# A change to a kernel

A Trainium2 kernel in raw Bass. Each change is traced through the code before it is run; then its result is given, and at the end why.

## The inputs

From the reference program:

~~~python
D_MODEL = 1024
BATCH = 1
SEQ = 256
DEPTH = 2
CONV_W = D_MODEL // 4
CONV_WIDTH = 31
DIFF_HEADS = 4
DIFF_HD = D_MODEL // 16
DIFF_VD = 2 * DIFF_HD
DN_HEADS = 4
DN_HD = D_MODEL // 16
DN_CONV = 5
DN_CHUNK = 64
Q_BLOCK = 128
ROPE_THETA = 10000.0
MIX_WIDTH = CONV_W + DIFF_HEADS * DIFF_VD + DN_HEADS * DN_HD
D_FF = 11 * D_MODEL // 4
N_EXPERTS = 8
TOP_K = 2
D_FF_EXPERT = 7 * D_MODEL // 2
N_DENSE = (DEPTH + 1) // 2
N_MOE = DEPTH // 2
DEEPNORM_ALPHA = (2 * DEPTH) ** 0.25
DEEPNORM_BETA = (8 * DEPTH) ** -0.25
LN_EPS = 1e-5
PROJ_SIZES = (2 * CONV_W,
              DIFF_HEADS * 2 * DIFF_HD,
              DIFF_HEADS * 2 * DIFF_HD,
              DIFF_HEADS * DIFF_VD,
              3 * DN_HEADS * DN_HD,
              DN_HEADS * DN_HD,
              2 * DN_HEADS,
              2 * DN_HEADS)
PROJ_DIM = sum(PROJ_SIZES)
DEPTH_2 = 1
GRID_W = 64
N_HEADS = 8
N_KV_HEADS = 2
HEAD_DIM = 64
GQA_GROUP = N_HEADS // N_KV_HEADS
LRU_BLOCKS = 8
LRU_C = 8.0
def setup_inputs(seed=0):
    out = dict(first_inputs(seed))
    for name, value in second_inputs(seed + 1).items():
        if name != "x":
            out[name + "_2"] = value
    return out
def setup_inputs(seed=0):
    import zlib
    import numpy as np
    out = dict(_drawn_inputs(seed))
    spreads = {}
    factors = {'conv_dw_b': 2.954,
     'conv_ln_g': 5.244,
     'conv_ln_b': 4.141,
     'diff_subln_g': 4.656,
     'dn_norm_g': 8.0,
     'norm1_g_2': 3.325,
     'q_norm_g_2': 25.804,
     'k_norm_g_2': 29.026,
     'ba_f_2': 64.0,
     'bx_f_2': 33.913,
     'ba_b_2': 64.0,
     'bx_b_2': 46.804,
     'norm2_g_2': 14.404,
     'up_conv_b_2': 29.499,
     'final_g_2': 7.941,
     'lru_conv_b_2': 7.78}
    for name, (base, spread) in spreads.items():
        noise = np.random.default_rng([zlib.crc32(name.encode()), seed]).standard_normal(out[name].shape)
        drawn = base * np.exp(spread * noise) if base else spread * noise
        out[name] = __import__('jax').numpy.asarray(drawn.astype(out[name].dtype))
    for name, factor in factors.items():
        out[name] = (out[name] * factor).astype(out[name].dtype)
    return out
~~~

## The kernel

This version passes the check below. Parts that the changes do not touch are left out, as marked.

~~~python
from contextlib import ExitStack
import numpy as np
import concourse.bass as bass
from concourse import mybir
F32 = mybir.dt.float32
F32R = mybir.dt.float32r
ALU = mybir.AluOpType
ACT = mybir.ActivationFunctionType
AX = mybir.AxisListType.X
D = 1024
DC = 8
SLOT = 4096
# ... lines 13 to 71 left out
    def __init__(self, sem, per, base=0):
        self.sem, self.per, self.base = sem, per, base
    def __call__(self, rnd=0, i=-1):
        return self.sem, self.base + rnd * self.per + (i + 1 if i >= 0 else self.per)
class Chain:
    def __init__(self, e, sem):
        self.e, self.sem, self.n = e, sem, 0
# ... lines 79 to 82 left out
    def until(self, n):
        self.e.wait_ge(self.sem, n)
    def wait(self, back=0):
        if self.n > back:
            self.e.wait_ge(self.sem, self.n - back)
class Banks:
# ... lines 89 to 93 left out
        for sem, v in self.emptied.pop(b, ()):
            self.e.wait_ge(sem, v)
        return b
    def until(self, b, *signals):
        self.emptied[b] = signals
# ... lines 99 to 119 left out
def bc(ap, shape):
    return ap.to_broadcast(shape)
# ... lines 122 to 148 left out
    out, use, n = [], 0, len(widths)
# ... lines 150 to 163 left out
ROOT = {n: i for i, n in enumerate([f"{n}{l}" for l in range(2) for n in ("ss", "ssq", "r8", "ln_a", "ln_b")] +
# ... lines 165 to 183 left out
def two_blocks(nc, a):
    ctx = ExitStack()
    with ctx:
# ... lines 187 to 194 left out
        bank = [ctx.enter_context(nc.psum_tensor(f"bank{i}", [128, 512], F32)) for i in range(8)]
# ... lines 196 to 235 left out
        id4 = bc(ident[:, None, :], [128, 4, 128])
        XTf = flat(XT)
        acc = view(XTf, 2, 1024)
        A = Views(arena)
        mixT = A(8, 256)
        dn, dnr, zs = A(6, 256), A(2, 768), A(2, 256)
        bz, gz, tmp = A(2, 8), A(2, 8), A(6, 16)
        kq, ss = A(4, 256), A(2, 8)
# ... lines 244 to 262 left out
        A = Views(arena)
        rw, lg, w8 = A(8, 8), A(2, 8), A(8, 2, 8)
        A = Views(arena)
# ... lines 266 to 270 left out
        TH = [A(4, 256), A(4, 256)]
# ... lines 272 to 297 left out
        dn_turn, dnr_act, dnr_dve = sig("dn_turn", 4), sig("dnr_act", 2), sig("dnr_dve", 2)
        sq_out, ss_out = sig("sq_out", 2), sig("ss_out", 1)
        q_rows, q_dve, q_act = sig("q_rows", 2), sig("q_dve", 1), sig("q_act", 1)
        kq_unit, kq_turn, kq_out = sig("kq_unit", 2), sig("kq_turn", 2), sig("kq_out", 2)
# ... lines 302 to 335 left out
        r_diff, r_sel, flag_out = later(cv_taps, 2, 1), later(cv_var, 2, 1), later(ss_out, 2, 1)
# ... lines 337 to 345 left out
        gelu_out, lru_i, lru_th = later(sg_out, 2, 2), later(eg_out, 2, 8), later(dnr_act, 2, 2)
        lru_a, lru_rt = later(kq_out, 2, 2), later(bz_copy, 2, 2)
        s2_exp, s2_aT, mix_att2 = later(s_exp, 2, 8), later(s_aT, 2, 8), later(mix_att, 2, 2)
        l_abs, l_out, kv2_out = later(g_abs, 2, 1), later(lam_out, 2, 1), later(gz_in, 2, 2)
        q2_rot, xc_out, lru_sq, mix_lru = later(rot_out, 2, 2), later(dn_conv, 2, 4), later(cx_out, 2, 2), later(cv_mid, 2, 1)
# ... lines 351 to 440 left out
        def pe(e):
# ... lines 442 to 464 left out
            def mixer_front(l):
# ... lines 466 to 500 left out
                for t in range(2):
                    e.wait_ge(*kq_unit(l, t))
                    turn(bank[5 + t], [dnr[:, t, tok(j)] for j in range(4)]).then_inc(kq_turn.sem)
            def mixer_attention(l, done):
                B = Banks(e, (4, 5, 6))
                at = MIX[l]
                def rows_in_parts(n, rows, taken):
                    e.wait_ge(*ring_in(n))
                    w = slot(n)
                    for t in range(2):
# ... lines 511 to 514 left out
                        B.until(b, taken[t](l))
                        yield
                def rotary():
                    yield
                    for t in range(2):
# ... lines 520 to 522 left out
                        for h in range(2):
                            b = B.take()
                            turn(bank[b], [qkr[:, t, tok(4 * h + j)] for j in range(4)]).then_inc(qk_turn.sem)
                            B.until(b, qk_out(l, 2 * t + h))
# ... lines 527 to 535 left out
                def scores(n):
# ... lines 537 to 544 left out
                    B.until(b, s_exp(l, n))
                def turn_mix(n):
                    b = B.take()
                    e.wait_ge(*s_mix(l, n))
                    turn(bank[b], [E[:, n % 2, tok(j)] for j in range(2)]).then_inc(s_turn.sem)
                    B.until(b, s_aT(l, n))
                def out(n):
                    h = n // 2
                    b = B.take()
                    e.wait_ge(*s_aT(l, n))
                    sums(bank[b][:, 0:128], [(aT[:, n % 2, tok(j)], vr[:, j, tok(h)]) for j in range(2)]).then_inc(att.sem)
                    B.until(b, att_y(l, n))
                for i in range(10):
                    if i < 8:
                        scores(i)
                    yield
                    if 1 <= i < 9:
                        turn_mix(i - 1)
                    yield
                    if i >= 2:
                        out(i - 2)
                    yield
                for _ in range(3):
                    yield
                for t in range(2):
                    b = B.take()
                    e.wait_ge(*y_norm(l, t))
                    turn(bank[b], [yr[:, t, tok(j)] for j in range(4)]).then_inc(y_turn.sem)
                    B.until(b, mix_att(l, t))
                    yield
                e.wait_ge(*mix_cv(l))
                e.wait_ge(*mix_att(l))
                for s in range(2):
                    e.wait_ge(*ring_in(at + 6 + s))
                    w = slot(at + 6 + s)
                    for t in range(2):
                        while s + t == 2 and "delta" not in done:
                            yield
                        b = 4 + 2 * s + t
                        for q in range(6):
                            e.matmul(bank[b][:, :], mixT[:, q, tok(t)], w[:, q, :], start=q == 0, stop=False)
                            if q % 3 == 2:
                                yield
            def mixer_conv(l):
                for _ in range(2):
                    yield
                e.wait_ge(*cv_taps(l))
                sums(bank[7][:, 0:256], [(C("mean256"), cc_[:, j, :]) for j in range(2)]).then_inc(cv_sum.sem)
                yield
                yield
                e.wait_ge(*cv_sq(l))
                sums(bank[7][:, 0:256], [(C("mean256"), sg[:, j, :]) for j in range(2)]).then_inc(cv_sum.sem)
                yield
                yield
                yield
                e.wait_ge(s_pw, 16 * (l + 1))
                e.wait_ge(*cv_silu(l))
                sums(bank[7][:, 0:256], [(pw[:, j, 0:128], cc_[:, j, :]) for j in range(2)])
                sums(bank[7][:, 256:512], [(pw[:, j, 128:256], cc_[:, j, :]) for j in range(2)]).then_inc(cv_sum.sem)
            def mixer_delta(l, done):
                B = Banks(e, (0, 1, 2, 3))
                def heads(b):
                    return view(bank[b][:, :], 4, 128)
                def kT(h, t):
                    p = 64 * (h % 2)
                    return kq[p:p + 64, 2 + h // 2, tok(t)]
                def qT(h, t):
                    p = 64 * (h % 2)
                    return kq[p:p + 64, h // 2, tok(t)]
                def each(b, f, hs=range(4)):
                    last = None
                    for h in hs:
                        last = e.matmul(heads(b)[:, h, :], *f(h), start=True, stop=True)
                    return last
                def begin(step):
                    for dr in range(2):
                        i, t = 2 * step + dr, step if dr == 0 else 1 - step
                        G, tri, g4 = groups[l][i], C(f"tri{dr}"), gz[:, t, 4 * dr:4 * dr + 4]
                        b = B.take()
                        e.matmul(bank[b][:, 0:4], tri, g4, start=True, stop=True)
                        e.matmul(bank[b][:, 8:12], C("ones"), g4, start=True, stop=True).then_inc(g_sum.sem)
                        B.until(b, gl_out(l, i))
                        b = B.take()
                        each(b, lambda h: (bc(g4[:, h:h + 1], [128, 128]), tri)).then_inc(g_mat.sem)
                        B.until(b, dec_in(l, i))
                        yield
                def products(step):
                    for dr in range(2):
                        i, t = 2 * step + dr, step if dr == 0 else 1 - step
                        G = groups[l][i]
                        b = B.take()
                        each(b, lambda h: (kT(h, t), kT(h, t)), (0, 2)).then_inc(kk_even.sem)
                        e.wait_ge(*kk_even(l, i))
                        each(b, lambda h: (kT(h, t), kT(h, t)), (1, 3)).then_inc(kk_odd.sem)
                        B.until(b, kk_dec(l, i))
                        b = B.take()
                        b4 = bz[:, t, 4 * dr:4 * dr + 4]
                        each(b, lambda h: (bc(b4[:, h:h + 1], [128, 128]), ident)).then_inc(b_mat.sem)
                        B.until(b, L_out(l, i))
                        b = B.take()
                        each(b, lambda h: (kT(h, t), qT(h, t)), (0, 2)).then_inc(qk_even.sem)
                        e.wait_ge(*qk_even(l, i))
                        each(b, lambda h: (kT(h, t), qT(h, t)), (1, 3)).then_inc(qk_odd.sem)
                        B.until(b, Q_out(l, i))
                        yield
                def invert():
                    for k in range(LEVELS):
                        last = k == LEVELS - 1
                        for step in range(2):
                            for dr in range(2):
                                i = 2 * step + dr
                                G, n = groups[l][i], 4 * (k - 1) + i
                                b = B.take()
                                if k == 0:
                                    e.wait_ge(*masked(l, i))
                                    for h in range(4):
                                        ins = e.transpose(heads(b)[:, h, :], G.LM[:, h, :], ident)
                                    ins.then_inc(lm_turn.sem)
                                    B.until(b, inv_X0(l, i))
                                else:
                                    e.wait_ge(*(X_out(l, n - 4) if k > 1 else inv_X0(l, i)))
                                    each(b, lambda h: (G.LT[:, h, :], G.X[:, h, :])).then_inc(inv_P.sem)
                                    B.until(b, P_out(l, n))
# ... lines 668 to 670 left out
                        for step in range(2):
                            for dr in range(2):
# ... lines 673 to 681 left out
                                B.until(b, X_out(l, n))
# ... lines 683 to 685 left out
                        for step in range(2):
                            for dr in range(2):
# ... lines 688 to 693 left out
                                B.until(b, XT_out(l, n))
# ... lines 695 to 697 left out
                def solved():
                    for i in range(4):
# ... lines 700 to 706 left out
                        B.until(b, u_out(l, i))
                        if i > 1:
                            b = B.take()
                            each(b, lambda h: (pair(G.Rk, h // 2), G.XT[:, h, :])).then_inc(w_mm.sem)
                            B.until(b, w_out(l, i - 2))
                        if i % 2:
                            yield
                def state(step):
                    if step == 1:
                        for dr in range(2):
# ... lines 717 to 723 left out
                            B.until(b, v_out(l, dr))
                        yield
                    for dr in range(2):
# ... lines 727 to 735 left out
                        B.until(b, o_out(l, i))
# ... lines 737 to 741 left out
                        B.until(b, st_out(l, i))
# ... lines 743 to 755 left out
                for t in range(2):
# ... lines 757 to 759 left out
                    B.until(b, mix_dn(l, t))
# ... lines 761 to 964 left out
            def third_front():
# ... lines 966 to 973 left out
                def lru(dr, js):
                    for j in js:
# ... lines 976 to 981 left out
                        B.until(b, lru_i(0, 4 * dr + j))
# ... lines 983 to 990 left out
                n = IN2_AT + 3
                e.wait_ge(*ring_in(n))
                w = slot(n)
                for j in js:
                    o = bank[j // 2][:, 256 * (j % 2):256 * (j % 2) + 256]
                    sums(o, cols_of(w, j)[0:4], stop=False)
                    yield
                    ins = sums(o, cols_of(w, j)[4:8], start=False)
                    if j % 2:
                        ins.then_inc(gate_mm.sem)
                    yield
            def third_turns():
                for t in range(2):
                    e.wait_ge(*q2_rot(0, t))
                    turn(bank[2 + 2 * t], [qk[:, t, tok(j)] for j in range(4)]).then_inc(q2_turn.sem)
                    turn(bank[3 + 2 * t], [qk[:, t, 512 + 128 * j:640 + 128 * j] for j in range(2)]).then_inc(q2_turn.sem)
            def third_lru():
                e.wait_ge(*mix_lru(0))
                e.wait_ge(*gelu_out(0))
                for s in range(2):
                    e.wait_ge(*ring_in(OUT2_AT + s))
                    w = slot(OUT2_AT + s)
                    for t in range(2):
                        for q in range(4):
                            e.matmul(bank[2 * s + t][:, :], mixT2[:, 4 + q, tok(t)], w[:, 4 + q, :], start=q == 0, stop=False)
                            if q % 2:
                                yield
            def third_attention(gates, rest):
                B = Banks(e, (6, 7, 4, 5))
                def scores(n):
                    h, t = n // 2, n % 2
                    b = B.take()
                    for m in range(2):
                        p = 64 * m
                        if m:
                            e.wait_ge(*score2(0, 2 * n))
                        e.matmul(bank[b][:, 256 * m:256 * m + 256], qT2[p:p + 64, h, tok(t)], kT2[p:p + 64, h // 2, :],
                                 start=True, stop=True).then_inc(score2.sem)
                    B.until(b, s2_exp(0, n))
                def turn_s(n):
                    b = B.take()
                    e.wait_ge(*s2_exp(0, n))
                    turn(bank[b], [E2[:, n % 3, tok(j)] for j in range(4)]).then_inc(s2_turn.sem)
                    B.until(b, s2_aT(0, n))
                def out(n):
                    g, k = n // 4, n % 2
                    b = B.take()
                    e.wait_ge(*s2_aT(0, n))
                    for m in range(2):
                        ins = sums(bank[b][:, 64 * m:64 * m + 64],
                                   [(aT2[:, k, 256 * m + 128 * j:256 * m + 128 * j + 128], vr2[:, j, 64 * g:64 * g + 64])
                                    for j in range(2)])
                    ins.then_inc(att2.sem)
                    B.until(b, att2_y(0, n))
# ... lines 1045 to 1051 stand in the diff
                        if i > 6:
# ... lines 1053 to 1059 stand in the diff
                    e.wait_ge(*att2_y(0, 6 + t))
                    turn(bank[b], [yo[:, t, tok(j)] for j in range(4)]).then_inc(y2_turn.sem)
                    next(rest, None)
            def third():
                third_front()
                e.wait_ge(*q2_out(0))
                for _ in third_gates((0, 1)):
                    pass
                e.wait_ge(*kv2_out(0))
                e.wait_ge(*lru_i(0))
                third_turns()
                gates, rest = third_gates((2, 3)), third_lru()
                next(gates)
                e.wait_ge(*q2_T(0))
                third_attention(gates, rest)
                for _ in rest:
                    pass
                e.wait_ge(*mix_att2(0))
                project_out(2, mixT2, (0, 1, 2, 3), OUT2_AT)
            def last_feed():
                turn_split(HN2, 1, lambda t, h: [rms_out(1, 2 * t + h)])
                up, npair = Banks(e, (0, 1, 2, 3)), FF2 // 256
                for i, (kind, k, _, _) in enumerate(last_ff):
                    p = FF2_P + i
                    hi, lo = take_piece(p)
                    q = k % 2
                    if kind == "d":
                        e.wait_ge(*up_l(k))
                        for c in range(2):
                            for t in range(2):
                                for n in range(2):
                                    ins = three(bank[4 + 2 * t + n][:, :], e_th[q][:, 2 * c + t, :], e_tl[q][:, 2 * c + t, :],
                                                hi[:, 1024 * c + 512 * n:1024 * c + 512 * n + 512],
                                                lo[:, 1024 * c + 512 * n:1024 * c + 512 * n + 512],
                                                k == 0 and c == 0, k == npair - 1 and c == 1)
                    else:
                        b = up.take()
                        h3, l3 = view(hi[:, :], 8, 256), view(lo[:, :], 8, 256)
                        for f in range(2):
                            for c in range(8):
                                ins = three(bank[b][:, 256 * f:256 * f + 256], h3[:, c, tok(f)], l3[:, c, tok(f)],
                                            xh2[:, :, c, :], xl2[:, :, c, :], c == 0, c == 7)
                        up.until(b, up_conv(k, 0 if kind == "g" else 1))
                    ins.then_inc(piece.sem)
            e.wait_ge(s_x, 16)
            e.wait_ge(s_id, 16)
            turn_rows(X, 0, lambda t, h: [])
            mixer(0)
            keep_up(4, 0)
            turn_split(X, 0, lambda t, h: [ln_out(0, t + 2 * h)])
            gated(FF0_UNITS, FF0_P, 0, 2)
            keep_up(7, 0)
            turn_rows(X, 1, lambda t, h: [ln_out(1, t + 2 * h)])
            mixer(1)
# ... lines 1114 to 1122 left out
        def dve(e):
            ch = Chain(e, s_dch)
            def tt(out, x, y, op):
                return e.tensor_tensor(out, x, y, op)
# ... lines 1127 to 1217 left out
            def conv_taps(l, js, srcs):
                m = len(js)
                for k in (0, 1, 3, 4):
                    for i, j in enumerate(js):
                        if k == 0:
                            e.wait_ge(*dn_mid(l, j | 1))
                        else:
                            ch.wait(m - 1 - (i if k == 4 else 0))
                        ins = tap(dn[:, j, :], srcs[i], col(f"dw{l}", 5 * j + k), k - 2)
                        if k == 4:
                            ins.then_inc(dn_conv.sem)
                        else:
                            ch(ins)
            def conv_rows(l):
                at = [0, 0]
                for j in range(2):
                    e.wait_ge(*cx_out(l, j))
                    at[j] = ch(ts(cc_[:, j, :], cx[:, j, :], col(f"cw{l}", 31 * j + 15), col(f"cb{l}", j), ALU.mult, ALU.add))
                taps = [k for k in range(31) if k != 15]
                for i, k in enumerate(taps):
                    for j in range(2):
                        ch.until(at[j])
                        ins = tap(cc_[:, j, :], cx[:, j, :], col(f"cw{l}", 31 * j + k), k - 15)
                        if i < 29 or j == 0:
                            at[j] = ch(ins)
                        else:
                            ins.then_inc(cv_taps.sem)
                    yield
            def mixer_front(l):
                rows_left = conv_rows(l)
                def put_in(n):
                    for _ in range(n):
                        next(rows_left, None)
                for j in range(2):
                    e.wait_ge(*sg_out(l, j))
                    tt(cx[:, j, :], bank[5][:, 256 * j:256 * j + 256], sg[:, j, :], ALU.mult).then_inc(cx_out.sem)
                put_in(12)
                conv_taps(l, range(4), [bank[j // 2][:, 256 * (j % 2):256 * (j % 2) + 256] for j in range(4)])
                conv_taps(l, range(4, 6), [bank[2][:, 256 * j:256 * j + 256] for j in range(2)])
                put_in(4)
                if l == 0:
                    e.wait_ge(s_rows, 16)
                for t in range(2):
                    e.wait_ge(*bz_copy(l, t))
                    tt(gz[:, t, :], bank[3 + t][:, 264:272], row(f"dtb{l}"), ALU.add).then_inc(gz_in.sem)
                T = [tmp[:, k, :] for k in range(6)]
                e.wait_ge(*gz_in(l))
                stt(T[0], gzf, -1.0, gzf, ALU.mult, ALU.max).then_inc(g_abs.sem)
                e.wait_ge(*g_exp(l))
                log1p_small(T[0], T[1], tmpf[:, 32:80], 16)
                ch(ts(T[1], gzf, 0.0, None, ALU.max))
                ch.wait()
                ch(tt(T[0], T[0], T[1], ALU.add))
                ch.wait()
# ... lines 1272 to 1278 stand in the diff
                for t in range(2):
                    e.wait_ge(*sq_out(l, t))
                    ch(e.tensor_reduce(ss[:, t, :], sq[:, t, :].rearrange("p (h d) -> p h d", d=64), AX, ALU.add))
                ch.wait()
                n = ROOT[f"ss{l}"]
# ... lines 1284 to 1296 stand in the diff
                ch.wait()
                e.tensor_reduce(lv[:, 0:2], lt.rearrange("p (a b) -> p a b", b=64), AX, ALU.add).then_inc(lam_in.sem)
                ch(ts(gs, row(f"sub{l}"), 1.0 - LAM0[l], None, ALU.mult))
                e.wait_ge(*lam_exp(l))
                ch(tt(lv[:, 4:5], lv[:, 3:4], lv[:, 2:3], ALU.subtract))
                ch.wait()
                ts(lv[:, 4:5], lv[:, 4:5], -LAM0[l], None, ALU.add).then_inc(lam_out.sem)
                put_in(31)
            def mixer_attention(l):
                def rotary():
                    yield
                    for t in range(2):
                        if t:
                            yield
                        x3 = qkr[:, t, :].rearrange("p (g d) -> p g d", d=64)
                        r3 = flat(E).rearrange("p (g d) -> p g d", d=64)
                        cc = bc(C("c1")[:, None, 64 * t:64 * t + 64], [128, 16, 64])
                        e.wait_ge(*rot_mul(l, t))
                        ch(tt(x3, x3, cc, ALU.mult))
                        ch.wait()
                        tt(x3, x3, r3, ALU.add).then_inc(rot_out.sem)
                yield
                e.wait_ge(*k_rows(l, 0))
                e.tensor_copy(qkr[:, 0, 512:1024], bank[4][:, :]).then_inc(k_dve.sem)
                yield
                yield
                yield
                r = rotary()
                next(r, None)
                yield
                next(r, None)
                e.wait_ge(*v_rows(l, 0))
                e.tensor_copy(vr[:, 0, :], bank[6][:, :]).then_inc(v_dve.sem)
                yield
                next(r, None)
                yield
                next(r, None)
                yield
                def scores(n):
                    s8 = sm[:, n % 2, :]
                    b = att_bank["score", n]
                    e.wait_ge(*score(l, 2 * n + 1))
                    ch(e.tensor_reduce(s8[:, 0:2], bank[b][:, :].rearrange("p (m k) -> p m k", m=2), AX, ALU.max))
                    ch.wait()
                    ts(s8[:, 2:4], s8[:, 0:2], -0.125, None, ALU.mult).then_inc(s_max.sem)
                def mix(n):
                    e2, s8 = E[:, n % 2, :], sm[:, n % 2, :]
                    e.wait_ge(*s_exp(l, n))
                    ch(e.reciprocal(s8[:, 6:8], s8[:, 4:6]))
                    ch.wait()
                    ch(ts(e2[:, 0:256], e2[:, 0:256], s8[:, 6:7], None, ALU.mult))
                    e.wait_ge(*lam_out(l))
                    ch(tt(s8[:, 7:8], s8[:, 7:8], lv[:, 4:5], ALU.mult))
                    ch.wait()
                    stt(e2[:, 0:256], e2[:, 256:512], s8[:, 7:8], e2[:, 0:256], ALU.mult, ALU.add).then_inc(s_mix.sem)
# ... lines 1352 to 1395 left out
            def mixer_delta(l):
# ... lines 1397 to 1433 left out
                def invert():
                    for k in range(LEVELS):
                        last = k == LEVELS - 1
                        for step in range(2):
                            for dr in range(2):
# ... lines 1439 to 1444 left out
                                else:
                                    e.wait_ge(*inv_P(l, 4 * (k - 1) + i))
                                    tt(G.P, heads(b), bc(C(f"m{dr}{k}")[:, None, :], [128, 4, 128]), ALU.mult).then_inc(P_out.sem)
# ... lines 1448 to 1533 left out
                for t in range(2):
                    o3 = oac[:, t, :].rearrange("p (h d) -> p h d", d=64)
                    ch(tt(o3, o3, bc(r8[:, 4 * t:4 * t + 4][:, :, None], [128, 4, 64]), ALU.mult))
                    ch.wait()
                    ch(tt(o3, o3, bc(row(f"dng{l}")[:, None, :], [128, 4, 64]), ALU.mult))
# ... lines 1539 to 1602 left out
            def router():
# ... lines 1604 to 1606 left out
                def first_of(src, mx, out):
                    ch(e.tensor_reduce(mx, src, AX, ALU.max))
                    ch.wait()
                    ch(tt(W[0], src, bc(mx, one), ALU.is_equal))
# ... lines 1611 to 1633 left out
                ch(tt(W[2], W[2], bc(both, one), ALU.mult))
                ch.wait()
                ch(tt(W[3], W[3], bc(part, one), ALU.mult))
# ... lines 1637 to 1736 left out
            def third_front():
# ... lines 1738 to 1750 left out
                for n, g in enumerate((row("qg"), row("kg"))):
                    ch(tt(cos[n], c2, bc(g[:, None, :], [128, 2, 64]), ALU.mult))
                    for i in range(4):
                        o = 16 * (i ^ 1)
                        ch(tt(sin[n][:, :, 16 * i:16 * i + 16], s2[:, :, 16 * i:16 * i + 16],
                              bc(g[:, o:o + 16][:, None, :], [128, 2, 16]), ALU.mult))
# ... lines 1757 to 1762 left out
                                ch.wait(1 - (i if k == 3 else 0))
                            ins = tap(xc[:, j, :], bank[4 + j // 2][:, 256 * (j % 2):256 * (j % 2) + 256], col("lw", 4 * j + k), k - 2)
                            if k == 3:
                                ins.then_inc(xc_out.sem)
                            else:
                                ch(ins)
                def turned_by(x, r, n, shape, table):
                    for i in range(4):
                        o = 16 * (i ^ 1)
                        ch(tt(r[..., 16 * i:16 * i + 16], x[..., o:o + 16], table(sin[n][:, :, 16 * i:16 * i + 16], shape + [16]), ALU.mult))
                    ch.wait()
                    ch(tt(x, x, table(cos[n], shape + [64]), ALU.mult))
                    ch.wait()
                    ch(tt(x, x, r, ALU.add))
                for t in range(2):
                    x, r = (view(v[:, t, 0:512], 8, 64) for v in (qk, rot))
                    e.wait_ge(*q2_out(0, t))
                    ch.wait()
                    ch(tt(r, x, x, ALU.mult))
                    ch.wait()
                    ch(e.tensor_reduce(ss20[:, 8 * t:8 * t + 8], r, AX, ALU.add))
                    ch.wait()
                    turned_by(x, r, 0, [128, 8], lambda v, s: bc(v[:, t, None, :], s))
                x, r = (v.rearrange("p t (g d) -> p t g d", g=2) for v in (kraw, rotk))
                for t in range(2):
                    e.wait_ge(*kv2_rows(0, t))
                    ch(e.tensor_copy(kraw[:, t, :], bank[2 + t][:, 0:128]))
                ch.wait()
                ch(tt(flat(rotk), flat(kraw), flat(kraw), ALU.mult))
                ch.wait()
                ch(e.tensor_reduce(ss20[:, 16:20], view(flat(rotk), 4, 64), AX, ALU.add))
                ch.wait()
                n = ROOT["ss2"]
                ask_root(n, ss20, ss20, 1 / 64, 1e-6)
                turned_by(x, r, 1, [128, 2, 2], lambda v, s: bc(v[:, :, None, :], s))
                for t in range(2):
                    e.tensor_copy(vr2[:, t, :], bank[2 + t][:, 128:256]).then_inc(kv2_out.sem)
                newton(n, ss20)
                ch(ts(ss20[:, 0:16], ss20[:, 0:16], 0.125, None, ALU.mult))
                ch.wait()
                for t in range(2):
                    x = view(qk[:, t, 0:512], 8, 64)
                    ch(tt(x, x, bc(ss20[:, 8 * t:8 * t + 8][:, :, None], [128, 8, 64]), ALU.mult))
                    for g in range(2):
                        ins = tt(view(qk[:, t, 512 + 128 * g:640 + 128 * g], 2, 64),
                                 bc(kraw[:, t, 64 * g:64 * g + 64][:, None, :], [128, 2, 64]),
                                 bc(ss20[:, 16 + 2 * t + g:17 + 2 * t + g][:, :, None], [128, 2, 64]), ALU.mult)
                    ins.then_inc(q2_rot.sem)
            def third_lru():
                for dr in range(2):
                    th, H = TH[dr], hs[dr]
                    e.wait_ge(*turned(3))
                    e.wait_ge(*lru_a(0, dr))
                    n = ch(tt(H, LA[dr], LA[dr], ALU.mult))
# ... lines 1817 to 1823 stand in the diff
                    ch(e.memset(TH[dr][:, :, at:at + 1], 1.0))
                    ch.wait()
                    e.wait_ge(*lru_ix(0, 4 * dr + 3))
                    n = ch(tt(II[dr], II[dr], TH[dr], ALU.mult))
                    yield
                    ch.until(n)
                    for j in range(4):
                        if dr == 0:
                            n = ch(e.tensor_tensor_scan(hs[0][:, j, :], LA[0][:, j, :], II[0][:, j, :], 0.0, ALU.mult, ALU.add))
                        else:
                            n = ch(e.tensor_tensor_scan(hs[1][:, j, ::-1], LA[1][:, j, ::-1], II[1][:, j, ::-1], 0.0,
                                                        ALU.mult, ALU.add))
                        if j == 1:
                            yield
                ch.until(n)
                n = ch(tt(hs[0], hs[0], hs[1], ALU.add))
                yield
                ch.until(n)
                e.wait_ge(*gelu_out(0))
                tt(mixT2[:, 4:8, :], hs[0], gy, ALU.mult).then_inc(mix_lru.sem)
            def third_attention():
                def scores(n):
                    s8 = sm2[:, n % 4, :]
                    e.wait_ge(*score2(0, 2 * n + 1))
                    ch(e.tensor_reduce(s8[:, 0:2], bank[att2_bank["score", n]][:, :].rearrange("p (m k) -> p m k", m=2), AX, ALU.max))
                    ch.wait()
                    ts(s8[:, 2:4], s8[:, 0:2], -1.0, None, ALU.mult).then_inc(s2_max.sem)
                def turn_s(n):
                    s8 = sm2[:, n % 4, :]
                    e.wait_ge(*s2_exp(0, n))
                    e.reciprocal(s8[:, 6:8], s8[:, 4:6]).then_inc(s2_sum.sem)
                def out(n):
                    h, t = n // 2, n % 2
                    s8 = sm2[:, n % 4, :]
                    e.wait_ge(*att2(0, n))
                    e.wait_ge(*s2_sum(0, n))
                    tt(view(yo[:, t, tok(h)], 2, 64), view(bank[att2_bank["out", n]][:, 0:128], 2, 64),
                       bc(s8[:, 6:8][:, :, None], [128, 2, 64]), ALU.mult).then_inc(att2_y.sem)
                for i in range(11):
                    if i < 8:
                        scores(i)
                    yield
                    if 2 <= i < 10:
                        turn_s(i - 2)
                    if i >= 3:
                        out(i - 3)
            def last_feed():
                npair = FF2 // 256
                rms_rows(1, [HN2[:, t, :] for t in range(2)], gain, (0, 1))
                turn_split(1)
                for i, (kind, k, _, _) in enumerate(last_ff):
                    q = k % 2
                    if i + 2 < len(last_ff):
                        split_rest(FF2_P + i + 2, 6)
# ... lines 1878 to 1928 left out
        def act(e):
            def copy(out, x):
                return e.activation(out, x, ACT.Copy)
            def f(out, x, fn, bias=0.0, scale=1.0):
                return e.activation(out, x, fn, bias=bias, scale=scale)
            def give_root(n, v):
# ... lines 1935 to 1939 left out
                f(y, v, ACT.Sqrt).then_inc(root_out.sem)
# ... lines 1941 to 1946 left out
            def rms_rows(rnd, done):
                f(newt[:, 1, 23:24], ident[:, 0:1], ACT.Sqrt)
# ... lines 1949 to 1953 left out
            def mixer_front(l):
# ... lines 1955 to 1976 left out
                for t in range(2):
                    e.wait_ge(*dn_turn(l, 2 * t))
                    copy(dnr[:, t, 0:512], bank[(7, 1)[t]][:, :]).then_inc(dnr_act.sem)
                give_root(ROOT[f"ss{l}"], ss)
# ... lines 1981 to 2048 left out
            def mixer_conv(l):
# ... lines 2050 to 2052 left out
                f(cx[:, 0, :], cx[:, 0, :], ACT.Sqrt).then_inc(cv_root.sem)
# ... lines 2054 to 2210 left out
                    with e.If(v):
                        expert(ex, 2)
                    with e.Else():
                        expert(ex, 1)
            def third_front():
                e.wait_ge(*l_abs(0))
                f(lm2, lm2, ACT.Exp, 0.0, -1.0).then_inc(l_exp.sem)
                for j in range(4):
                    e.wait_ge(*xr_mm(0, j // 2))
                    f(xc[:, j, :], bank[4 + j // 2][:, 256 * (j % 2):256 * (j % 2) + 256], ACT.Identity, col("lb", j),
                      col("lw", 4 * j + 2)).then_inc(xc_mid.sem)
                def gates(dr, js):
                    for j in js:
                        i = 4 * dr + j
                        b = bank[(6, 7, 4, 5)[j]]
                        e.wait_ge(*lru_mm(0, i))
                        f(LA[dr][:, j, :], b[:, 0:256], ACT.Sigmoid, col(("baf", "bab")[dr], j))
                        f(II[dr][:, j, :], b[:, 256:512], ACT.Sigmoid, col(("bxf", "bxb")[dr], j)).then_inc(lru_i.sem)
                def tanh(dr):
                    e.wait_ge(*lru_i(0, 4 * dr + 3))
                    for j in range(4):
                        ins = f(TH[dr][:, j, :], LA[dr][:, j, :], ACT.Tanh, 0.0, ls[:, 4 * dr + j:4 * dr + j + 1])
                    ins.then_inc(lru_th.sem)
                for t in range(2):
                    e.wait_ge(*q2_rows(0, t))
                    copy(qk[:, t, 0:512], bank[t][:, :]).then_inc(q2_out.sem)
                    gates(0, (2 * t, 2 * t + 1))
                e.wait_ge(*l_out(0))
                tanh(0)
                gates(1, range(4))
                tanh(1)
                give_root(ROOT["ss2"], ss20)
                e.wait_ge(*lru_th(0))
                for dr in range(2):
                    for j in range(4):
                        ins = f(LA[dr][:, j, :], LA[dr][:, j, :], ACT.Exp, 0.0, ls[:, 4 * dr + j:4 * dr + j + 1])
                    ins.then_inc(lru_a.sem)
                for t in range(2):
                    e.wait_ge(*q2_turn(0, 2 * t))
                    copy(qT2[:, :, tok(t)], view(bank[2 + 2 * t][:, :], 4, 128)).then_inc(q2_T.sem)
                    e.wait_ge(*q2_turn(0, 2 * t + 1))
                    copy(kT2[:, :, tok(t)], view(bank[3 + 2 * t][:, 0:256], 2, 128)).then_inc(q2_T.sem)
            def third_attention():
                def scores(n):
                    e2, s8, b = E2[:, n % 3, :], sm2[:, n % 4, :], bank[att2_bank["score", n]]
                    e.wait_ge(*s2_max(0, n))
                    if n > 2:
                        e.wait_ge(*s2_turn(0, n - 3))
                    for m in range(2):
                        ins = e.activation(e2[:, 256 * m:256 * m + 256], b[:, 256 * m:256 * m + 256], ACT.Exp,
                                           bias=s8[:, 2 + m:3 + m], scale=1.0, accum_out=s8[:, 4 + m:5 + m])
                    ins.then_inc(s2_exp.sem)
                def turn_s(n):
                    e.wait_ge(*s2_turn(0, n))
# ... lines 2265 to 2280 stand in the diff
                for t in range(2):
                    e.wait_ge(*y2_turn(0, t))
                    copy(mixT2[:, 0:4, tok(t)], view(bank[att2_bank["y", t]][:, :], 4, 128)).then_inc(mix_att2.sem)
            def last_feed():
                e.wait_ge(*mix_lru(0))
                split_round(FF2_P)
                split_round(FF2_P + 1)
                rms_rows(1, lambda t: x_sum(4, 2 * t + 1))
                turn_split(1)
                for i, (kind, k, _, _) in enumerate(last_ff):
                    q = k % 2
                    if i + 2 < len(last_ff):
                        split_round(FF2_P + i + 2)
                    if kind == "d":
                        continue
                    b = bank[up_bank(kind, k)]
                    dst = e_h[q][:, :] if kind == "g" else e_y[:, half(q)]
                    c0 = 2 * k + (0 if kind == "g" else FF2 // 128)
                    e.wait_ge(*piece(FF2_P + i))
                    if k > 1:
                        e.wait_ge(*up_l(k - 2))
                    for j in range(2):
                        ins = f(dst[:, 256 * j:256 * j + 256], b[:, 256 * j:256 * j + 256], ACT.Identity, col("ub", c0 + j),
                                col("uw", 3 * (c0 + j) + 1))
                    ins.then_inc(up_mid.sem)
                    if kind == "g":
                        e.wait_ge(*up_conv(k, 0))
                        f(dst, dst, ACT.Gelu_apprx_tanh).then_inc(up_gelu.sem)
                    else:
                        e.wait_ge(*up_mul(k))
                        if k > 1:
                            e.wait_ge(*piece(FF2_P + last_ff.index(("d", k - 2, FF2_AT + 3 * ((k - 2) // 2) + 2, k % 2))))
                        copy(e_th[q][:, :, :], view(e_h[q][:, :], 4, 128)).then_inc(up_h.sem)
                rms_rows(2, lambda t: x_sum(5, 2 * t + 1))
            turn_rows(0)
            e.wait_ge(s_cols, 16)
            e.wait_ge(s_rows, 16)
            mixer(0)
            layer_norm(0)
            turn_split(0)
            gated(FF0_UNITS, FF0_P, 0, 2, MOE_P)
            layer_norm(1)
            turn_rows(1)
            mixer(1)
            layer_norm(2)
            turn_rows(2)
            router()
            experts()
            layer_norm(3)
            rms_rows(0, lambda t: ln_out(3, 2 + t))
            turn_rows(3)
            third_front()
            third_attention()
            last_feed()
        def pool(e):
            def tt(out, x, y, op):
                return e.tensor_tensor(out, x, y, op)
            def mixer_front(l):
                for t in range(2):
                    u = dnr[:, t, 0:512]
                    e.wait_ge(*dnr_act(l, t))
                    tt(sq[:, t, :], u, u, ALU.mult).then_inc(sq_out.sem)
            def mixer_attention(l):
                def rotary():
                    r3 = flat(E).rearrange("p (g d) -> p g d", d=64)
                    e.wait_ge(*ss_out(l))
                    for t in range(2):
                        x3 = qkr[:, t, :].rearrange("p (g d) -> p g d", d=64)
                        s_a = bc(C("s1")[:, None, 64 * t:64 * t + 32], [128, 16, 32])
                        s_b = bc(C("s1")[:, None, 64 * t + 32:64 * t + 64], [128, 16, 32])
                        e.wait_ge(*(q_act(l) if t else q_dve(l)))
# ... lines 2352 to 2368 left out
            def mixer_delta(l):
                def by(out, x, s4):
                    return tt(out, x, bc(s4[:, :, None], [128, 4, 64]), ALU.mult)
                def products(step):
                    for dr in range(2):
# ... lines 2374 to 2376 left out
                        tt(G.LM, G.LT, bc(C(f"m{1 - dr}0")[:, None, :], [128, 4, 128]), ALU.mult).then_inc(masked.sem)
# ... lines 2378 to 2382 left out
                def scaled():
                    for i in range(4):
                        step, dr = i // 2, i % 2
                        G, t = groups[l][i], step if dr == 0 else 1 - step
                        k3 = dnr[:, t, 256:512].rearrange("p (h d) -> p h d", d=64)
                        v3 = dnr[:, t, 512:768].rearrange("p (h d) -> p h d", d=64)
# ... lines 2389 to 2405 left out
            def mixer(l):
# ... lines 2407 to 2410 left out
                e.wait_ge(*kq_unit(l))
# ... lines 2412 to 2545 left out
~~~

## The check

Each version is built for the chip and then run in the instruction-level simulator with its race detector on. The run must end, and the outputs must be finite and agree with the reference within bounds. A version can fail by a data race, a semaphore race, a deadlock, NaN or inf, wrong values, a read of memory that it has not written, or a refusal by the build. The simulator fills memory that was never written with NaN and refuses most reads of bytes that still belong to an earlier tile.

## Change 1, to the kernel above

~~~diff
--- before.py
+++ after.py
@@ -1045,7 +1045,7 @@
                 for i in range(11):
                     if i < 8:
                         scores(i)
-                        if i in (2, 3, 5):
+                        if i < 3:
                             next(gates, None)
                     if 2 <= i < 10:
                         turn_s(i - 2)
@@ -1053,7 +1053,7 @@
                             next(rest, None)
                     if i >= 3:
                         out(i - 3)
-                        if i > 6:
+                        if i > 5:
                             next(rest, None)
                 for t in range(2):
                     b = B.take()
@@ -1272,7 +1272,6 @@
                 for t in range(2):
                     ins = stt(gz[:, t, :], T[0][:, 8 * t:8 * t + 8], -1.0, T[5][:, 0:8], ALU.mult, ALU.mult)
                 ins.then_inc(gz_out.sem)
-                put_in(4)
                 for t in range(2):
                     e.wait_ge(*dn_turn(l, 2 * t + 1))
                     e.tensor_copy(dnr[:, t, 512:768], bank[2 * t][:, 0:256]).then_inc(dnr_dve.sem)
@@ -1284,13 +1283,13 @@
                 ask_root(n, ss, ss, 1e-6)
                 newton(n, ss)
                 ts(ss[:, :, 0:4], ss[:, :, 0:4], 0.125, None, ALU.mult).then_inc(ss_out.sem)
+                e.wait_ge(*ss_out(l))
+                e.wait_ge(*dnr_act(l))
+                for t in range(2):
+                    q3 = dnr[:, t, 0:512].rearrange("p (h d) -> p h d", d=64)
+                    tt(q3, q3, bc(ss[:, t, :][:, :, None], [128, 8, 64]), ALU.mult).then_inc(kq_unit.sem)
                 e.wait_ge(*q_rows(l, 0))
                 e.tensor_copy(qkr[:, 0, 0:512], bank[3][:, :]).then_inc(q_dve.sem)
-                e.wait_ge(*ss_out(l))
-                e.wait_ge(*dnr_act(l))
-                for t in range(2):
-                    q3 = dnr[:, t, 0:512].rearrange("p (h d) -> p h d", d=64)
-                    tt(q3, q3, bc(ss[:, t, :][:, :, None], [128, 8, 64]), ALU.mult).then_inc(kq_unit.sem)
                 dl = row(f"dlam{l}")
                 ch(tt(lt[:, 0:64], dl[:, 0:64], dl[:, 64:128], ALU.mult))
                 ch(tt(lt[:, 64:128], dl[:, 128:192], dl[:, 192:256], ALU.mult))
@@ -1817,7 +1816,6 @@
                     ch.until(n)
                     stt(th, H, 1.0, th, ALU.add, ALU.mult).then_inc(lru_sq.sem)
                 yield
-                yield
                 for dr in range(2):
                     at = 0 if dr == 0 else 255
                     e.wait_ge(*lru_rt(0, dr))
@@ -2265,16 +2263,15 @@
                     if n > 1:
                         e.wait_ge(*att2(0, n - 2))
                     copy(aT2[:, n % 2, :], bank[att2_bank["turn", n]][:, :]).then_inc(s2_aT.sem)
+                for dr in range(2):
+                    e.wait_ge(*lru_sq(0, dr))
+                    f(TH[dr], TH[dr], ACT.Sqrt, 0.0, -1.0).then_inc(lru_rt.sem)
                 for i in range(11):
                     if i < 8:
                         scores(i)
-                    if i == 1:
-                        for dr in range(2):
-                            e.wait_ge(*lru_sq(0, dr))
-                            f(TH[dr], TH[dr], ACT.Sqrt, 0.0, -1.0).then_inc(lru_rt.sem)
                     if 2 <= i < 10:
                         turn_s(i - 2)
-                    if i == 5:
+                    if i == 4:
                         for j in (0, 2):
                             e.wait_ge(*gate_mm(0, j // 2))
                             f(gy[:, j:j + 2, :], view(bank[j // 2][:, :], 2, 256), ACT.Gelu_apprx_tanh).then_inc(gelu_out.sem)
~~~

### Trace

1. The hunks in order.
   - PE `third_attention`: the `gates` steps move from i = 2, 3, 5 to i = 0, 1, 2 (bank 1, `gate_mm`). The second `rest` step starts at i = 6 instead of 7 (banks 0 to 3, `mix_lru`, `gelu_out`).
   - DVE `mixer_front`: one `put_in(4)` goes (`cc_`, `cv_taps`).
   - DVE `mixer_front`: the two `kq_unit` multiplies (`dnr`, `ss`) move ahead of the `q_dve` copy (bank 3 to `qkr`).
   - DVE `third_lru`: one empty `yield` goes.
   - ACT `third_attention`: both Sqrt on `TH` (`lru_sq`, `lru_rt`) move ahead of the loop, and the Gelu of banks 0 and 1 moves from i = 5 to i = 4.

2. Gates: do three steps still finish the generator's work? `next(gates)` before the attention runs j = 2, first half. Three more steps run j = 2 second half, j = 3 first half, and j = 3 second half with `ins.then_inc(gate_mm.sem)`. They fall at i = 0, 1, 2, so `gate_mm(0, 1)` arrives at PE i = 2. All write `bank[j // 2]` = bank 1, in halves 0:256 and 256:512. The j = 3 start clears bits of the bank, but the j = 2 group is already complete by then. Bank 1's previous reader is the ACT `q2_out` copy; `e.wait_ge(*q2_out(0))` in `third` precedes all of it.

3. ACT Sqrt: can waiting for `lru_sq` before `scores(0)` close a cycle? DVE's first lru segment waits for `turned(3)` and `lru_a(0, dr)`; ACT raises the latter in `third_front`, earlier in its queue. DVE `scores(0)` and `scores(1)` need only PE's `score2`. PE's takes run 6, 7, 4, then 5 for `turn_s(0)`, which alone needs `s2_exp(0)`. So neither DVE's first two `scores` nor its `lru_sq` depends on an `s2_exp` from ACT. ACT passes, and the Sqrt reads `TH` behind the `stt` that raised `lru_sq`. No cycle.

4. DVE's removed yield: is anything waited for too early? The segments become: 1 `lru_sq`; 2 memset and multiply for dr 0; 3 two scans; 4 two scans and dr 1's multiply; 5 two scans; 6 two scans and the add; 7 `mix_lru`. Segment 2 waits for `lru_rt`, which ACT now gives before its `scores(0)`. The memset follows that wait, so it cannot meet the Sqrt's write to `TH`. `lru_ix` is still waited for before each multiply.

5. PE i = 6: does the earlier `next(rest)` block something that `mix_lru` needs? The takes are i = 3: 6, 7, 4; i = 4: 5, 6, 7; i = 5: 4, 5, 6; i = 6: 7 (score 6), 4 (turn 4), 5 (out 3).
   - Score 6 needs `att2_y(0, 1)`, from DVE trip 4.
   - Turn 4 needs `s2_exp(0, 5)`.
   - Out 3 needs `s2_aT(0, 3)`, from ACT trip 5.
   Then PE waits for `mix_lru`. With one segment per DVE trip, segment 7 runs ahead of DVE `scores(6)`, whose product PE has already issued. It waits for `gelu_out`, from ACT trip 4, where `gate_mm` is already present and `turn_s(2)` needs only PE trip 4. The DVE driver is left out. The old code's eight segments had to finish by the yield after `scores(7)`, since PE blocked at trip 7 before `out(4)`; with one segment removed and the PE wait moved by one trip, the pairing is kept.

6. Gelu at ACT i = 4: the old point followed `s2_max(5)`, behind dr 1's multiply in old segment 5. The new point follows `s2_max(4)`, behind that same multiply, now in segment 4. Its relation to the lru work is unchanged. `rest` writes banks 0 and 1 only after `gelu_out(0)`, and 2 and 3 after the `q2_T` wait in `third`. Steps of `rest` rise from nine to ten against eight yields, and `next(rest, None)` tolerates the surplus.

7. The removed `put_in(4)`: `conv_rows` has thirty trips, and the final `put_in(31)` exhausts it whatever ran before. `cv_taps` still comes on the last trip. `Chain` counts issued items, so `ch.until(at[j])` keeps its meaning. No other data passes through the removed call.

8. `kq_unit` ahead of `q_dve`: are its inputs ready? `ss_out` is raised just above and waited for. Pool's reads of `dnr` in `sq` end at `sq_out`, which DVE waited for before the reduce, so overwriting `dnr[:, t, 0:512]` is safe. `dnr_act` is already met, because Pool's `sq_out` needed it. The new order adds no prerequisite that could hang.

9. What did the old order protect? PE waits for `kq_unit(l, t)` and later, in delta's `begin`, takes banks 0, 1, 2, 3. The fourth take writes bank 3, which `e.tensor_copy(qkr[:, 0, 0:512], bank[3][:, :])` reads. Formerly that copy preceded `kq_unit` on DVE; now it follows. Could PE write bank 3 during the copy? The Trainium skill's PSUM page says that two engines on one bank and quadrant at once raise a collision, so a wait on `q_dve` or something later is needed. Delta's driver, where its first waits must stand (`gz_out` too is waited for in no printed line), is left out, as are `Banks.take` and the mixer's interleaving. The printed lines show neither that wait nor its absence. Pool's rotary does wait for `q_dve` before using `qkr`, so that reader is covered.

10. Weighing: the attention edits shift three engines together and no cycle closes; the conv edit drains fully. The riskiest access is PE's first use of bank 3 after `kq_unit`, whose deciding lines are left out, so a data race there is possible but not shown. For the third block, the riskiest new wait is PE's for `mix_lru` at i = 6, closed by DVE's segment 7 running ahead of `scores(6)`. The forecast is a pass, with the bank 3 ordering as the main doubt.

Verdict before the run: it passes the check (chance of passing: 60 in 100).

### Result

The version failed with a data race.

~~~text
PsumBankConflict: PSUM bank conflict (core 0): PE WRITE(bank3) and the earlier DVE READ(bank3) both use PSUM bank 3, partitions 0-31, and nothing orders them: the earlier instruction is DVE instruction #103 and engine PE is only synchronized with DVE instructions through #102.
Prior Instruction I-21099 : DVE TensorCopy wait:S[s_q_rows]>=1 out=[dt.float32@b_arena_set:[[23808, 128], [1, 512]]] in=[dt.float32@bank3_set:[[512, 128], [1, 512]]]  update:S[s_q_dve]++1
Current Instruction I-256 :  PE Matmult out=[dt.float32@bank3_set:[[512, 128], [1, 128]]] in=[dt.float32@b_cst_set+512:[[3584, 128], [1, 128]], dt.float32@b_arena_set+5660:[[23808, 128], [0, 128]]] start_tensor_calc=True stop_tensor_calc=True tile_size=(128, 128) tile_position=(0, 0) 
~~~

## Trying a fix

Step 9 found this fault: DVE #103 is the `q_dve` copy reading bank 3, now behind the `kq_unit` multiplies. I-256 is PE's fourth take in `begin`, ordered only through #102. That take needs `q_dve`; a wait there keeps the new DVE order.

~~~diff
--- before.py
+++ after.py
@@ -604,4 +604,5 @@
             def mixer_delta(l, done):
                 B = Banks(e, (0, 1, 2, 3))
+                B.until(3, q_dve(l))
                 def heads(b):
                     return view(bank[b][:, :], 4, 128)
~~~

The first take of bank 3 now waits for the copy of the same layer. No cycle should follow: the copy needs only `q_rows(l, 0)`, which PE had to issue before its `kq_unit` wait in the old order too. The remaining risk is an access elsewhere that relied on `kq_unit` following the copy, or a fault in the attention edits that the first message hid. A pass is likely. Chance of passing: 82 in 100.

The patched version passed the check.

The run confirms that the wait on `q_dve` orders the `qkr` copy before PE's first write of bank 3, with no deadlock; the patched version was not run on a chip. The patch cures the fault and keeps the multiplies ahead of the copy. Putting the copy back ahead of the multiplies would also order it, but it would undo that hunk. The attention hunks and the removed `put_in(4)` passed together, and none was tested alone.

## Why change 1 failed

Two engines may not use one PSUM bank on the same partitions unless a wait orders them; the message states this rule. The Trainium skill's PSUM page makes it a chip hazard too: overlapping accesses raise an error and spoil reads, and an early matmul would overwrite the rows still to be copied (not run). Before the change the copy stood ahead of the `kq_unit` multiplies, so PE's `e.wait_ge(*kq_unit(l, t))` covered it.

The trace in hindsight. The forecast of a pass, in step 10 and the verdict, was wrong. Step 9 had the fault: it named the copy, the fourth take, bank 3 and the old order through `kq_unit`. It then left open that a later wait might stand elsewhere, and step 10 turned this doubt into a pass.

The printed code pointed the other way. `begin` is whole and has no wait of its own. `B` is made new in `mixer_delta`, and the printed loop of `Banks.take` waits only for what `self.emptied.pop(b, ())` holds, for which no printed line records a signal before the first take of bank 3. In the passing code the `kq_unit` wait already covered the copy, so no `q_dve` wait was needed there, and the diff adds none on PE. Step 9 called `Banks.take` left out, although its waiting loop is printed. Delta's driver is left out, so the printed lines made a missing wait likely, and the message settled it.

Step 8 asked only whether the moved multiplies had their inputs, not what their earlier signal released. The take orders, the segments listed in step 4 and the step counts in steps 2 to 6 hold on recount. The patched version passed, so no second fault was hidden from the check.

To carry over. When an increment is moved ahead of another instruction on the same engine, list what the waiter on that increment goes on to read or write, and check whether the overtaken instruction writes what it reads, or reads or writes what it writes, or uses the same PSUM bank and partitions from another engine, with no other wait between them; a bank pool made new, with no signal recorded for a bank, gives no protection on its first take.
